# A change to a kernel

A Trainium2 kernel in raw Bass for eight cores. Each change is traced through the code before it is run; then its result is given, and at the end why.

## The inputs

From the reference program:

~~~python
D_MODEL = 1024
BATCH = 8
SEQ = 8192
DEPTH = 1
DEC_BATCH = 16
DEC_SEQ = 4096
PAST_LEN = 128
GRID_W = 64
N_MEM = 256
F_GROUPS = 4
F_GROUP_DIM = 96
F_WIDTH = F_GROUPS * F_GROUP_DIM
NA_HEADS = 6
NA_HEAD_DIM = 64
NA_WIDTH = NA_HEADS * NA_HEAD_DIM
CA_HEADS = 4
CA_HEAD_DIM = 64
CA_WIDTH = CA_HEADS * CA_HEAD_DIM
NA_KH_MAX = 8
NA_KW = 16
NA_QBLK = 16
NA_KBLK = 32
N_BRANCH = 3
IN_SPLITS = (F_WIDTH, F_WIDTH, 3 * NA_WIDTH, NA_WIDTH, CA_WIDTH, CA_WIDTH, N_BRANCH * D_MODEL)
IN_WIDTH = F_WIDTH * 2 + NA_WIDTH * 4 + CA_WIDTH * 2 + N_BRANCH * D_MODEL
EPS = 1e-6
NEG = -1e30
kernel_name = "hybrid_fnet_natten_memory_encoder"
def setup_inputs(seed: int = 0) -> dict:
    key = jax.random.key(seed)
    ks = jax.random.split(key, 16)
    f32 = jnp.float32
    nrm = lambda k, shape, s: jax.random.normal(k, shape, f32) * s
    return {
        "x_prompt": nrm(ks[0], (BATCH, SEQ, D_MODEL), 1.0),
        "x_sample": nrm(ks[1], (DEC_BATCH, DEC_SEQ, D_MODEL), 1.0),
        "mem_prompt": nrm(ks[2], (BATCH, N_MEM, D_MODEL), 1.0),
        "mem_sample": nrm(ks[3], (DEC_BATCH, N_MEM, D_MODEL), 1.0),
        "g_norm": 1.0 + nrm(ks[4], (DEPTH, D_MODEL), 0.02),
        "w_in": nrm(ks[5], (DEPTH, D_MODEL, IN_WIDTH), D_MODEL ** -0.5),
        "na_rpb": nrm(ks[6], (DEPTH, NA_HEADS, 2 * NA_KH_MAX - 1, 2 * NA_KW - 1), 0.1),
        "g_mem": 1.0 + nrm(ks[7], (DEPTH, D_MODEL), 0.02),
        "w_mem_kv": nrm(ks[8], (DEPTH, D_MODEL, 2 * CA_WIDTH), D_MODEL ** -0.5),
        "w_f_out": nrm(ks[9], (DEPTH, F_WIDTH, D_MODEL), F_WIDTH ** -0.5),
        "w_na_out": nrm(ks[10], (DEPTH, NA_WIDTH, D_MODEL), NA_WIDTH ** -0.5),
        "w_ca_out": nrm(ks[11], (DEPTH, CA_WIDTH, D_MODEL), CA_WIDTH ** -0.5),
        "w_out": nrm(ks[12], (DEPTH, D_MODEL, D_MODEL), D_MODEL ** -0.5),
        "g_final": 1.0 + nrm(ks[13], (D_MODEL,), 0.02),
    }
~~~

## The kernel

This version passes the check below. Parts that the changes do not touch are left out, as marked.

~~~python
import numpy as np
from contextlib import ExitStack
import concourse.bass as bass
import concourse.mybir as mybir
from concourse.bass_utils import run_bass_kernel_spmd
F32 = mybir.dt.float32
BF16 = mybir.dt.bfloat16
AF = mybir.ActivationFunctionType
ALU = mybir.AluOpType
D = 1024
EPS = 1e-6
NCORES = 8
GM_OFF = 2432
SLACK = 4.0
# ... lines 15 to 20 stand in the diff
    def __len__(self):
        return len(self.a)
    def push(self, x):
        a = self.a
        a.append(x)
        i = len(a) - 1
        while i > 0:
            p = (i - 1) >> 1
            if a[p] <= x:
# ... lines 30 to 52 left out
class Pool:
    def __init__(self, name, aps, psum=False, fifo=False):
        self.name = name
        self.aps = aps
        self.psum = psum
        self.fifo = fifo
        self.free = [(0.0, i) for i in range(len(aps))]
        self.prev = [[] for _ in aps]
        self.waiting = []
        self.nseq = 0
        self.nextseq = 0
        self.raw = set()
class Tile:
    __slots__ = ('pool', 'buf', 'seq', 'w', 'r', 'users', 'left', 'fin', 'free_t', 'prev', 'ap', 'sem', 'want')
    def __init__(self, pool=None, ap=None, sem=None):
        self.pool = pool
        self.ap = ap
        self.buf = None
        self.w = []
        self.r = []
        self.users = []
        self.left = 0
        self.fin = 0.0
        self.free_t = 0.0
        self.prev = []
        self.sem = sem
        self.seq = 0
        self.want = None
        if pool is not None:
            self.seq = pool.nseq
            pool.nseq += 1
    @property
    def a(self):
        return self.ap if self.pool is None else self.pool.aps[self.buf]
class Unit:
# ... lines 88 to 94 stand in the diff
        self.es = es
        self.psem = {e: es.enter_context(nc.semaphore('prog_' + e)) for e in ['pe', 'act', 'dve', 'pool']}
        self.dsem = {}
        self.units = []
        self.hint = 0.0
    def hop(self, a, b):
        if a.sem is not None:
            return 0.1
        if a.eng == b.eng:
            return 0.0 if a.eng == 'pe' else 0.07
        return 0.27 if a.eng == 'pe' else 0.14
    def op(self, eng, fns, cost, reads=(), writes=(), adds=(), alloc=(), after=(), dma=None, nbytes=0, hint=None, mode=0):
        u = Unit()
        u.mode = mode
        uid = len(self.units)
        deps = set(after)
        for t in reads:
            deps.update(t.w)
            if t.pool is not None and t.pool.psum:
                deps.update(t.r)
        for t in writes:
            deps.update(t.w)
            deps.update(t.r)
        deps.discard(uid)
        tiles = []
        for t in list(reads) + list(writes) + list(adds) + list(alloc):
            if t not in tiles:
                tiles.append(t)
        for t in reads:
            t.r.append(uid)
        for t in writes:
            t.w = [uid]
            t.r = []
        for t in adds:
            t.w.append(uid)
        for t in tiles:
            t.users.append(uid)
        u.eng = eng
        u.fns = fns if isinstance(fns, list) else [fns]
        u.deps = deps
        u.cost = cost
        u.sem = dma
        u.nbytes = nbytes
        u.hint = self.hint if hint is None else hint
        u.tiles = tiles
        u.writes = list(writes) + list(adds)
        u.users = []
        u.fin = None
        u.done = False
        self.units.append(u)
        return uid
    def dma(self, eng, out, in_, nbytes, sem, reads=(), writes=(), adds=(), after=(), hint=None):
        fn = lambda e, out=out, in_=in_: e.dma_start(out=out(), in_=in_())
        return self.op(eng, fn, 0.0, reads=reads, writes=writes, adds=adds, after=after, dma=sem, nbytes=nbytes, hint=hint)
# ... lines 149 to 159 left out
    def _order(self):
# ... lines 161 to 169 left out
        for i in range(n - 1, -1, -1):
# ... lines 171 to 176 left out
            if u.sem is not None:
# ... lines 178 to 191 left out
        while left:
# ... lines 193 to 221 left out
            late = 0.0
# ... lines 223 to 225 left out
            for t in need:
# ... lines 227 to 237 left out
                if t in u.writes and f[0] > late:
                    late = f[0]
# ... lines 240 to 242 left out
            for t in u.writes:
                if t.pool is not None and t.buf is not None and t.free_t > late:
                    late = t.free_t
# ... lines 246 to 259 left out
            if u.sem is not None:
# ... lines 261 to 303 left out
    def emit(self):
# ... lines 305 to 308 left out
        for u in U:
            if u.sem is not None:
                name, t = u.sem
                u.sem = name if t is None else '%s_%d' % (name, t.buf)
                if u.sem not in self.dsem:
                    self.dsem[u.sem] = self.es.enter_context(nc.semaphore('d_' + u.sem))
# ... lines 315 to 317 left out
        for e in self.ENG:
            for i in order[e]:
                u = U[i]
                if u.sem is not None:
# ... lines 322 to 327 left out
        for e in self.ENG:
            L = lists[e]
            wd = {}
            for i in order[e]:
# ... lines 332 to 342 left out
                for k, v in need.items():
# ... lines 344 to 347 left out
                    L.append(lambda en, sem=sem, v=v: en.wait_ge(sem, v))
                for fn in u.fns[:-1]:
                    L.append(fn)
                if u.sem is not None:
                    sem = self.dsem[u.sem]
                    L.append(lambda en, fn=u.fns[-1], sem=sem: fn(en).then_inc(sem, 16))
                else:
                    sem = self.psem[e]
                    L.append(lambda en, fn=u.fns[-1], sem=sem: fn(en).then_inc(sem, 1))
            for k, v in list(cnt.items()) + list(dcnt.items()):
                if v > 0 and wd.get(k, 0) < v:
                    wd[k] = v
                    sem = self.psem[k] if k in self.psem else self.dsem[k]
                    L.append(lambda en, sem=sem, v=v: en.wait_ge(sem, v))
# ... lines 362 to 382 left out
def c_act(n):
    return 0.172 + n / 1200.0
def c_dve(n, per=1.0):
    return 0.155 + n / (960.0 * per)
def c_mm(n):
    return max(n, 62) / 2400.0 + 0.0025
# ... lines 389 to 392 left out
def _consts():
# ... lines 394 to 398 left out
    for kind, L, nb in (('p', 128, 1), ('s', 64, 2)):
        H = L // 2 + 1
        N = 64 * L
        r = np.arange(L)
        sc = 1.0 / np.sqrt(96.0 * N)
# ... lines 404 to 449 left out
def build_nc():
    nc = bass.Bass("TRN2", target_bir_lowering=False)
    dt_in = lambda name, shape: nc.dram_tensor(name, list(shape), F32, kind="ExternalInput").ap()
    xp = dt_in("xp", [8192, D])
    xs = dt_in("xs", [2, 4096, D])
    mem = dt_in("mem", [3, 256, D])
# ... lines 456 to 458 left out
    w_1 = dt_in("w_1", [128, 8 * 384])
    w_a = dt_in("w_a", [128, 8 * 2432])
    w_b = dt_in("w_b", [128, 8 * 3072])
    w_kv = dt_in("w_kv", [128, 8 * 512])
    w_y = dt_in("w_y", [128, 8 * D])
    w_o = dt_in("w_o", [128, 8 * D])
    cst = {k: dt_in("c_" + k, v.shape) for k, v in _consts().items()}
    ebd = dt_in("eb", [128, 6 * 14 * 64])
    yp = nc.dram_tensor("yp", [8192, D], F32, kind="ExternalOutput").ap()
    ys = nc.dram_tensor("ys", [2, 4096, D], F32, kind="ExternalOutput").ap()
    yT = nc.dram_tensor("yT", [385, 16384], BF16).ap()
    kmd = nc.dram_tensor("kmd", [3, 128, 512], BF16).ap()
    vmd = nc.dram_tensor("vmd", [3, 128, 520], BF16).ap()
    with ExitStack() as es:
        T = Trk(nc, es)
        def at(name, off, shape, dt):
            return nc.alloc_sbuf_tensor_at(name, list(shape), dt, offset=BASE + off)
        places = []
        def size(shape, dt):
            return int(np.prod(shape[1:])) * (2 if dt == BF16 else 4)
        def static(name, off, shape, dt):
            places.append((name, off, size(shape, dt)))
            return Tile(ap=at(name, off, shape, dt)[:], sem=name)
        def pool(name, offs, shape, dt, **k):
            for o in offs:
                places.append((name, o, size(shape, dt)))
            return Pool(name, [at('%s_%d' % (name, i), o, shape, dt)[:] for i, o in enumerate(offs)], **k)
        pair_t = [es.enter_context(nc.psum_tensor("pp%d" % i, [128, 1024], F32)) for i in range(2)]
        banks = [p[:, i * 512:(i + 1) * 512] for p in pair_t for i in range(2)]
        banks += [es.enter_context(nc.psum_tensor("ps%d" % i, [128, 512], F32))[:] for i in range(4)]
        PS = Pool('ps', banks, psum=True)
# ... lines 490 to 504 stand in the diff
            o = sm[0]
            sm[0] += (nbytes + 31) // 32 * 32
            return static(name, o, shape, dt)
        ident = small('ident', 256, [128, 128], BF16)
        gn_t = small('gn_t', 32, [128, 8], F32)
        gmm_t = small('gmm_t', 32, [128, 8], F32)
# ... lines 511 to 516 stand in the diff
        o = o_Y
        Wf1 = static('Wf1', o, [128, 8, 384], BF16); o += 6144
        cs96 = static('cs96', o, [96, 98], BF16); o += 224
        WFT = pool('WfT', [o, o + 1024], [96, 4, 128], BF16); o += 2048
        Wkv = static('Wkv', o, [128, 8, 512], BF16); o += 8192
        MT = pool('memT', [o, o + 4096], [128, 8, 256], BF16); o += 8192
# ... lines 523 to 534 stand in the diff
            return 'act' if cp_ctr[0] % 2 else 'dve'
        def uids_of(*names):
            out = []
            for i, u in enumerate(T.units):
                for t in u.tiles:
                    if (t.pool is not None and t.pool.name in names) or (t.pool is None and t.sem in names):
                        out.append(i)
                        break
            return out
        known = {}
        def users_at(off, n):
            key = (frozenset(x[0] for x in places if x[1] < off + n and off < x[1] + x[2]), len(T.units))
# ... lines 547 to 549 left out
        def later(name, off, shape, dt):
            return Tile(pool2(name, [off], shape, dt))
        def pool2(name, offs, shape, dt, **k):
            used = [users_at(o, size(shape, dt)) for o in offs]
            p = pool(name, offs, shape, dt, **k)
            for i in range(len(offs)):
                T.occupy(p, i, used[i])
            return p
        def load_cast(X1, parts, src, pre):
            spans, o = [], 0
            for tl, ap, w, sc, sct in parts:
                spans.append((o, o + w, tl, ap, sc, sct))
                o += w
            for p0 in range(0, o, 2048):
                p1 = min(o, p0 + 2048)
                pre()
                s = Tile(X1)
                T.dma('sp', lambda s=s, p0=p0, p1=p1: s.a[:, 16:16 + p1 - p0], lambda p0=p0, p1=p1: src[:, p0:p1], (p1 - p0) * 512, (X1.name, s), writes=[s])
                for a0, a1, tl, ap, sc, sct in spans:
                    c0, c1 = max(a0, p0), min(a1, p1)
# ... lines 570 to 578 stand in the diff
            for i in range(len(p.aps)):
                t0 = Tile(p)
                t0.want = i
                p.raw.add(i)
                T.op('pool', lambda e, t0=t0: fn(e, t0), 0.3, writes=[t0], hint=hint)
        def transpose_h(xn, hT, eng, dst_ap=None, adds=()):
            b = bank()
            bv = lambda: b.a.bitcast(BF16).rearrange("p (k t) -> p k t", k=8)
            T.op('pe', [lambda e, k=k: e.transpose(out=bv()[:, k, :], in_=xn.a[:, k * 128:(k + 1) * 128], identity=ident.a) for k in range(8)],
                 8 * c_mm(128), reads=[xn, ident], writes=[b], alloc=[hT])
            dst = (lambda: hT.a) if dst_ap is None else dst_ap
            if eng == 'act':
                T.op('act', lambda e: e.activation(out=dst(), in_=bv(), func=AF.Copy), c_act(1024), reads=[b], adds=[hT])
            else:
                T.op('dve', lambda e: e.tensor_copy(out=dst(), in_=bv()), c_dve(1024, 2.0), reads=[b], adds=[hT])
        def transpose_dma(dst, dst_ap, src, src_ap, nbytes, sem):
            T.op('sp', lambda e: e.dma_start_transpose(out=dst_ap(), in_=src_ap()), 0.0, reads=[src], writes=[dst], dma=(sem, dst), nbytes=2 * nbytes)
        T.hint = -100.0
        T.op('dve', lambda e: e.memset(mh.a, -0.5), 0.1, writes=[mh])
        T.dma('sp', lambda: gn_t.a, lambda: gn[:, :], 4096, ('gn', None), writes=[gn_t])
# ... lines 599 to 607 stand in the diff
            bv = lambda b=b: b.a.bitcast(BF16).rearrange("p (k t) -> p k t", k=8)
            T.op('pe', [lambda e, k=k, g=g, bv=bv: e.transpose(out=bv()[0:96, g, :], in_=Wf1.a[:, k, g * 96:(g + 1) * 96], identity=ident.a) for g in range(4)],
                 4 * c_mm(128), reads=[Wf1, ident], writes=[b], alloc=[wt])
            copy_op(alt(), lambda wt=wt: wt.a, lambda bv=bv: bv()[0:96, 0:4, :], 512, [b], writes=[wt])
            b2 = bank()
            T.op('pe', [lambda e, g=g, wt=wt, b2=b2: e.matmul(b2.a[:, g * 98:(g + 1) * 98], lhsT=wt.a[:, g, :], rhs=cs96.a, start=True, stop=True) for g in range(4)],
                 4 * c_mm(98), reads=[wt, cs96], writes=[b2])
            copy_op(alt(), lambda k=k: Wp.a[:, k, :].rearrange("p (ri g j) -> p g ri j", ri=2, g=4), lambda b2=b2: b2.a[:, 0:392].rearrange("p (g ri j) -> p g ri j", g=4, ri=2), 392, [b2], adds=[Wp])
        T.dma('sp', lambda: sgn.a, lambda: cst['sgn'][:, :], 512, ('sgn', None), writes=[sgn], hint=20.0)
        T.dma('sp', lambda: gmm_t.a, lambda: gmm[:, :], 4096, ('gmm', None), writes=[gmm_t], hint=20.0)
        for k in ('p', 's'):
            T.dma('sp', lambda k=k: f1[k].a.bitcast(F32), lambda k=k: cst['f1_' + k][:, :], 32768, ('f1' + k, None), writes=[f1[k]], hint=60.0)
        def load_R(pool_, kind, hint):
            n = KINDS[kind]['H'] * 128
            R = Tile(pool_)
            T.dma('sp', lambda: R.a[:, 0, 0:n].bitcast(F32), lambda: cst['r_' + kind][:, :], n * 256, ('R' + kind, None), adds=[R], hint=hint)
            T.op('dve', lambda e: e.tensor_scalar(out=R.a[:, 1, 0:n], in0=R.a[:, 0, 0:n], scalar1=sgn.a[:, 0:1], scalar2=None, op0=ALU.mult), c_dve(n, 4.0), reads=[R, sgn], adds=[R], hint=hint)
            return R
# ... lines 626 to 636 stand in the diff
            vt = Tile(VMT)
            for hp in range(2):
                b = bank()
                T.op('pe', [lambda e, k=k, hp=hp, b=b: e.matmul(b.a[:, 0:256], lhsT=Wkv.a[:, k, hp * 128:(hp + 1) * 128], rhs=mt.a[:, k, :], start=(k == 0), stop=(k == 7)) for k in range(8)],
                     8 * c_mm(256), reads=[mt, Wkv], writes=[b], alloc=[kt])
                copy_op('act', lambda hp=hp: kt.a[:, hp, :], lambda b=b: b.a[:, 0:256], 256, [b], adds=[kt])
            T.op('pool', lambda e: e.memset(vt.a[:, :, :, 64:65], 1.0), 0.3, adds=[vt])
            for ck in range(2):
                b = bank()
                T.op('pe', [lambda e, k=k, ck=ck, b=b: e.matmul(b.a[:, 0:256], lhsT=mt.a[:, k, ck * 128:(ck + 1) * 128], rhs=Wkv.a[:, k, 256:512], start=(k == 0), stop=(k == 7)) for k in range(8)],
                     8 * c_mm(256), reads=[mt, Wkv], writes=[b], alloc=[vt])
                copy_op('dve', lambda ck=ck: vt.a[:, ck, :, 0:64], lambda b=b: b.a[:, 0:256].rearrange("p (h d) -> p h d", h=4), 256, [b], adds=[vt])
            T.dma('sp', lambda: kmd[mi], lambda: kt.a.rearrange("p a b -> p (a b)"), 131072, ('kmd%d' % mi, None), reads=[kt], writes=[kmdt[mi]])
            T.dma('sp', lambda: vmd[mi], lambda: vt.a.rearrange("p a b c -> p (a b c)"), 133120, ('vmd%d' % mi, None), reads=[vt], writes=[vmdt[mi]])
        kmdt = [Tile() for _ in range(3)]
        vmdt = [Tile() for _ in range(3)]
        xp_c = xp.rearrange("(r c) d -> r (c d)", c=64)
# ... lines 654 to 687 stand in the diff
            col0 = 0 if kind == 'p' else 8192
            Gs = []
            T.hint = base
            for q in range(2):
# ... lines 692 to 707 stand in the diff
                        for i in range(nk):
                            k1 = k0 + i
                            both = 0 < k1 < H - 1
                            rv = lambda s, k1=k1: R.a[:, :, (k1 * 2 + s) * 64:(k1 * 2 + s) * 64 + 64]
                            fns.append(lambda e, i=i, k1=k1, b=b, G=G, bb=bb, both=both, rv=rv: e.matmul(b.a[0:98, i * 128:(i + 1) * 128].rearrange("p (d k) -> p d k", d=2), lhsT=G.a[:, bb * L + k1, :], rhs=rv(0), start=True, stop=not both))
# ... lines 713 to 745 stand in the diff
        gf_t = later('gf_t', o_R + 29184, [128, D], F32)
        n = 6 * 14 * 64
# ... lines 748 to 761 stand in the diff
        WinB = [later('WinB%d' % k, o_G + 512 + 6144 * k if k < 4 else o_G + 25088 + 6144 * (k - 4), [128, 3072], BF16) for k in range(8)]
        Wo = later('Wo', o_Y + 16384, [128, 8, D], BF16)
        Wf = later('Wf', o_Y, [128, 3, D], BF16)
        Wn = later('Wn', o_Y + 6144, [128, 3, D], BF16)
        Wc = later('Wc', o_Y + 12288, [128, 2, D], BF16)
        t_W = t_F2 + 30
        T.hint = t_W
        wh = [t_W]
        def step():
            wh[0] += 1.0
# ... lines 772 to 779 stand in the diff
        XE = pool2('xe', [o_XN + 32], [128, D + 1], F32)
        XN = pool2('xn', [o_XN + 4160], [128, D + 1], BF16)
        HT = pool2('hT', [o_XN + 6240 + 2048 * i for i in range(4)], [128, 8, 128], BF16)
        YB = pool2('ybuf', [o_XN + 14432 + 768 * i for i in range(2)], [128, 384], BF16)
        PC = pool2('Pc', [o_XN + 15968], [128, D], BF16)
        QT = pool2('qT', [o_XN + 18016, o_D + 49664, o_R + 15552], [128, 384], BF16)
        P4 = pool2('Pn', [o_R + 1536 * i for i in range(6)], [128, 6, 128], BF16, fifo=True)
        P5 = pool2('P5', [o_R + 9216], [128, 6, 128], BF16)
        VR = pool2('Vr', [o_R + 10752 + 800 * i for i in range(6)], [128, 6, 65], BF16)
        FT = pool2('FT', [o_X + 20544 + 2048 * i for i in range(2)], [128, 3, 128], BF16)
        NT = pool2('NT', [o_X + 21312 + 2048 * i for i in range(2)], [128, 3, 128], BF16)
        CT = pool2('CT', [o_X + 22080 + 2048 * i for i in range(2)], [128, 2, 128], BF16)
        XL = pool2('xl', [o_X + 4128 * i for i in range(2)], [128, D + 1], F32)
        T2 = pool2('th2', [o_X + 8256 + 2048 * i for i in range(4)], [128, 512], F32)
        MG = pool2('mrg', [o_X + 16448], [128, D], BF16)
        MTP = pool2('mT', [o_X + 18496], [128, D], BF16)
        KM = pool2('KmT', [o_KM], [128, 2, 256], BF16)
        VM = pool2('Vm', [o_KM + 1024], [128, 2, 4, 65], BF16)
        init(VR, lambda e, t: e.memset(t.a[:, :, 64:65], 1.0), t_W)
        init(P5, lambda e, t: e.memset(t.a, 0.0), t_W)
# ... lines 800 to 807 left out
        def run_seq(xa, ya, yc0, nt, mi, g0):
# ... lines 809 to 813 left out
            H, K, V = {}, {}, {}
            def front(t):
                x = Tile(XE)
                T.dma('sp', lambda: x.a[:, 0:D], lambda: xa[t * 128:(t + 1) * 128, :], 524288, ('xe', x), writes=[x])
                xn = Tile(XN)
                h = H[t] = Tile(HT)
                ss = rms(x, lambda: x.a, xn, alloc=[h])
# ... lines 821 to 842 left out
            def tile(t):
# ... lines 844 to 855 left out
                for tau in taus:
# ... lines 857 to 863 left out
                    for hp in range(3):
                        for par in range(2):
                            bb = (b0, b1)[par]
                            fns.append(lambda e, hp=hp, par=par, bb=bb, kt=kt, m=m, qo=qo, n1=n1: e.matmul(bb.a[0:m, hp * n1:(hp + 1) * n1], lhsT=kt.a[64 * par:64 * par + 64, hp, 0:m], rhs=q.a[64 * par:64 * par + 64, hp * 128 + qo:hp * 128 + qo + n1], start=True, stop=True))
                    T.op('pe', fns, 6 * 0.0275, reads=[kt, q], writes=[b0, b1], alloc=[P], mode=1)
                    for par in range(2):
                        bb = (b0, b1)[par]
# ... lines 871 to 882 left out
                nk = len(taus)
# ... lines 884 to 898 left out
                for hp in range(2):
                    for ck in range(2):
                        for par in range(2):
                            bb = (b0, b1)[par]
                            fns.append(lambda e, hp=hp, ck=ck, par=par, bb=bb: e.matmul(bb.a[:, (hp * 2 + ck) * 128:(hp * 2 + ck + 1) * 128], lhsT=km.a[64 * par:64 * par + 64, hp, ck * 128:(ck + 1) * 128], rhs=qc.a[64 * par:64 * par + 64, hp * 128:(hp + 1) * 128], start=True, stop=True))
                T.op('pe', fns, 8 * 0.0275, reads=[km, qc], writes=[b0, b1], alloc=[pc], mode=1)
                for par in range(2):
                    bb = (b0, b1)[par]
# ... lines 907 to 924 left out
                xl = Tile(XL)
                T.dma('sp', lambda: xl.a[:, 0:D], lambda: xa[t * 128:(t + 1) * 128, :], 524288, ('xl', xl), writes=[xl])
                mrg = Tile(MG)
                for half in range(2):
                    acc = None
                    for bi, (act_, W_, nkc) in enumerate(((f_, Wf, 3), (n_, Wn, 3), (c_, Wc, 2))):
                        col = bi * 1024 + half * 512
                        t2 = Tile(T2)
                        bg = bank()
                        ug = T.op('pe', mm8(bg, 512, h, col, W=WinB), 8 * c_mm(512), reads=[h] + WinB, writes=[bg], alloc=[t2])
                        T.op('act', lambda e, t2=t2, bg=bg: e.activation(out=t2.a, in_=bg.a, func=AF.Tanh, scale=0.5), c_act(512), reads=[bg], writes=[t2])
                        by = bank()
                        T.op('pe', [lambda e, kc=kc, by=by, act_=act_, W_=W_, half=half, nkc=nkc: e.matmul(by.a, lhsT=act_.a[:, kc, :], rhs=W_.a[:, kc, half * 512:(half + 1) * 512], start=(kc == 0), stop=(kc == nkc - 1)) for kc in range(nkc)],
                             nkc * c_mm(512), reads=[act_, W_], writes=[by], after=[ug])
                        T.op('dve', lambda e, t2=t2, by=by: e.scalar_tensor_tensor(out=t2.a, in0=t2.a, scalar=1.0, in1=by.a, op0=ALU.add, op1=ALU.mult), c_dve(512), reads=[t2, by], writes=[t2])
                        if bi == 0:
                            acc = t2
                        elif bi == 1:
                            T.op('dve', lambda e, t2=t2, acc=acc: e.tensor_tensor(out=acc.a, in0=acc.a, in1=t2.a, op=ALU.add), c_dve(512), reads=[acc, t2], writes=[acc])
                        else:
                            T.op('dve', lambda e, t2=t2, acc=acc, half=half: e.tensor_tensor(out=mrg.a[:, half * 512:(half + 1) * 512], in0=acc.a, in1=t2.a, op=ALU.add), c_dve(512), reads=[acc, t2], adds=[mrg])
                mt = Tile(MTP)
                transpose_dma(mt, lambda: mt.a.rearrange("p (k t) -> p k t", k=8), mrg, lambda: mrg.a, 262144, 'mT')
                for half in range(2):
# ... lines 949 to 955 stand in the diff
                T.dma('pool', lambda: ya[t * 128:(t + 1) * 128, :], lambda: xl.a[:, 0:D], 524288, ('out', xl), reads=[xl])
            for t in range(nt + 3):
                if t < nt:
                    T.hint = t_B + (g0 + t + 1) * T0
                    front(t)
                if t >= 3:
                    T.hint = t_B + (g0 + t - 2) * T0
                    tile(t - 3)
        run_seq(xp, yp, 0, 64, 0, 0)
# ... lines 965 to 1002 left out
~~~

## The check

Each version is built for the chip and then run in the instruction-level simulator with its race detector on. The run must end, and the outputs must be finite and agree with the reference within bounds. A version can fail by a data race, a semaphore race, a deadlock, NaN or inf, wrong values, a read of memory that it has not written, or a refusal by the build. The simulator fills memory that was never written with NaN and refuses most reads of bytes that still belong to an earlier tile. The race detector takes semaphore waits and drains, with what follows from them, as order. Queue order serves between TensorE's matmuls and transposes, except in the row-tile case below; on another engine it does not order a compute instruction's write after an earlier compute instruction's read, whatever the distance. It also counts as data races, when nothing orders them, two engines on one PSUM bank and 32-partition quadrant, reads included; two matmuls from different row tiles of one tiling mode into one bank and quadrant; and two Pool instructions in which different Q7 cores both read or both write the same 16 partitions, the cores being counted from each operand's start partition. A wait on an engine's compute instruction covers its earlier compute instructions. Most reads of SBUF or PSUM bytes last written under another tensor's name are refused, padding included.

## Change 1, to the kernel above

~~~diff
--- before.py
+++ after.py
@@ -15,6 +15,8 @@
 OFF = dict(gf=0, q=384, k=768, v=1152, gna=1536, qca=1920, gca=2176)
 BASE = 16512
 EPSCOL = 32.0 * EPS ** 0.5
+EPS_HI = 0.03173828125
+EPS_LO = (EPSCOL ** 2 - EPS_HI ** 2) ** 0.5
 class Heap:
     def __init__(self):
         self.a = []
@@ -88,7 +90,7 @@
     __slots__ = ('eng', 'fns', 'deps', 'cost', 'sem', 'hint', 'tiles', 'writes', 'nbytes', 'users', 'ndep', 'ready', 'fin', 'done', 'dl', 'mode')
 class Trk:
     ENG = ['pe', 'act', 'dve', 'pool', 'sp']
-    DMA_RATE = 340e3
+    DMA_RATE = 315e3
     DMA_LAT = 2.2
     def __init__(self, nc, es):
         self.nc = nc
@@ -490,15 +492,17 @@
         PAIR = Pool('pair', [p[:] for p in pair_t], psum=True)
         bank = lambda: Tile(PS)
         o_D, o_G, o_X, o_XN, o_HT, o_WP, o_Y, o_R, o_SM = 0, 50176, 100352, 125216, 129312, 137760, 144032, 176800, 210080
-        D_pool = pool('Dsp', [o_D], [128, 196, 2, 64], BF16)
-        G_pool = [pool('G%d' % q, [o_G + q * 25088], [128, 128, 98], BF16) for q in range(2)]
+        D_pool = [pool('Dsp%d' % q, [o_D + 25088 * q], [128, 98, 2, 64], BF16) for q in range(2)]
+        D_all = at('D_all', o_D, [128, 196, 2, 64], BF16)[:]
+        G_pool = [pool('G0', [o_G], [128, 128, 98], BF16), None]
+        MX = pool('mx', [o_G + 25088 + 8288 * i for i in range(3)], [128, 2072], F32)
         Y_pool = pool('Yst', [o_Y], [128, 2, 8192], BF16)
         R_pool = pool('R', [o_R], [128, 2, 65 * 2 * 64], BF16)
-        x_at = [o_X + 8288 * i for i in range(3)] + [o_G + 25088 + 8288 * i for i in range(3)]
-        X1 = pool('x1', x_at, [128, 2072], F32)
-        XN1 = pool('xn1', [o_XN + 2048 * i for i in range(2)], [128, D], BF16)
-        HT1 = pool('h1T', [o_HT + 2048 * i for i in range(3)], [128, 8, 128], BF16)
-        junk = static('junk', o_HT + 6144, [128, D + 1], BF16)
+        x_at = [o_X + 4160 * i for i in range(6)]
+        X1 = pool('x1', x_at, [128, 2066], BF16)
+        XN1 = pool('xn1', [o_XN + 96 + 2048 * i for i in range(2)], [128, D], BF16)
+        HT1 = pool('h1T', [o_HT + 96 + 2048 * i for i in range(3)], [128, 8, 128], BF16)
+        junk = static('junk', o_HT + 6240, [128, D + 2], BF16)
         Wp = static('Wp', o_WP, [128, 8, 392], BF16)
         sm = [o_SM]
         def small(name, nbytes, shape, dt):
@@ -511,6 +515,7 @@
         sgn = small('sgn', 4, [128, 1], F32)
         mh = small('mh', 4, [128, 1], F32)
         SS = Pool('ss', [small('ss%d' % i, 4, [128, 1], F32).ap for i in range(4)])
+        S2 = Pool('ss2', [static('s2%d' % i, o_HT + 8320 + 32 * i, [128, 2], F32).ap for i in range(4)])
         RD = Pool('rden', [small('rd%d' % i, 24, [128, 6], F32).ap for i in range(4)])
         o_KM = sm[0]
         f1 = {k: static('f1_' + k, o_KM + 256 * i, [128, 128], BF16) for i, k in enumerate(('p', 's'))}
@@ -523,12 +528,12 @@
         KMT = pool('kmt', [o, o + 1024], [128, 2, 256], BF16); o += 2048
         VMT = pool('vmt', [o, o + 1056], [128, 2, 4, 65], BF16); o += 2112
         cp_ctr = [0]
-        def copy_op(eng, out, in_, n, reads, writes=(), adds=(), per=1.0, hint=None, scale=None):
+        def copy_op(eng, out, in_, n, reads, writes=(), adds=(), per=1.0, hint=None, scale=None, slow=1.0):
             if eng == 'act':
                 sc = 1.0 if scale is None else scale
-                return T.op('act', lambda e: e.activation(out=out(), in_=in_(), func=AF.Copy, scale=sc), c_act(n), reads=reads, writes=writes, adds=adds, hint=hint)
+                return T.op('act', lambda e: e.activation(out=out(), in_=in_(), func=AF.Copy, scale=sc), slow * c_act(n), reads=reads, writes=writes, adds=adds, hint=hint)
             if scale is None:
-                return T.op('dve', lambda e: e.tensor_copy(out=out(), in_=in_()), c_dve(n, per), reads=reads, writes=writes, adds=adds, hint=hint)
+                return T.op('dve', lambda e: e.tensor_copy(out=out(), in_=in_()), slow * c_dve(n, per), reads=reads, writes=writes, adds=adds, hint=hint)
             return T.op('dve', lambda e: e.tensor_scalar(out=out(), in0=in_(), scalar1=scale, scalar2=None, op0=ALU.mult), c_dve(n, per), reads=reads, writes=writes, adds=adds, hint=hint)
         def alt():
             cp_ctr[0] += 1
@@ -570,9 +575,9 @@
                     if c0 < c1:
                         copy_op(alt(), lambda ap=ap, c0=c0, c1=c1, a0=a0: ap()[:, c0 - a0:c1 - a0], lambda s=s, c0=c0, c1=c1, p0=p0: s.a[:, 16 + c0 - p0:16 + c1 - p0], c1 - c0,
                                 [s] + ([sct] if sct is not None else []), adds=[tl], per=2.0, scale=sc)
-        def rms(x, xv, jk, alloc=()):
+        def rms(x, xv, jk, alloc=(), n=None):
             ss = Tile(SS)
-            T.op('act', lambda e: e.activation(out=jk.a, in_=xv(), func=AF.Square, scale=1.0 / 32, accum_out=ss.a), c_act(1024) + 0.2, reads=[x], writes=[jk, ss], alloc=alloc)
+            T.op('act', lambda e: e.activation(out=jk.a if n is None else jk.a[:, 0:n], in_=xv(), func=AF.Square, scale=1.0 / 32, accum_out=ss.a), c_act(1024) + 0.2, reads=[x], writes=[jk, ss], alloc=alloc)
             T.op('pool', lambda e: e.tensor_tensor(out=ss.a, in0=ss.a, in1=mh.a, op=ALU.pow), 0.62, reads=[ss, mh], writes=[ss])
             return ss
         def init(p, fn, hint=None):
@@ -599,9 +604,10 @@
         T.dma('sp', lambda: ident.a.bitcast(F32), lambda: cst['ident'][:, :], 32768, ('ident', None), writes=[ident])
         T.dma('sp', lambda: cs96.a.bitcast(F32), lambda: cst['cs96'][:, :], 18816, ('cs96', None), writes=[cs96])
         def eps_cols(p, hint):
-            init(p, lambda e, t: [e.memset(t.a[:, 0:16], EPSCOL), e.memset(t.a[:, 2064:2072], EPSCOL)][1], hint)
-        eps_cols(X1, -100.0)
-        load_cast(X1, [(Wf1, lambda k=k: Wf1.a[:, k, :], 384, gn_t.a[:, k:k + 1], gn_t) for k in range(8)], w_1, lambda: None)
+            init(p, lambda e, t: [e.memset(t.a[:, o:o + 1], v) for o, v in ((14, EPS_HI), (15, EPS_LO), (2064, EPS_HI), (2065, EPS_LO))][3], hint)
+        init(MX, lambda e, t: [e.memset(t.a[:, 0:16], EPSCOL), e.memset(t.a[:, 2064:2072], EPSCOL)][1])
+        eps_cols(X1, -90.0)
+        load_cast(MX, [(Wf1, lambda k=k: Wf1.a[:, k, :], 384, gn_t.a[:, k:k + 1], gn_t) for k in range(8)], w_1, lambda: None)
         for k in range(8):
             b = bank()
             wt = Tile(WFT)
@@ -626,11 +632,11 @@
         def memory(mi, hint):
             T.hint = hint
             mt = Tile(MT)
-            x = Tile(X1)
-            T.dma('sp', lambda: x.a[:, 16:2064], lambda: mem[mi].rearrange("(p two) d -> p (two d)", two=2), 1048576, ('x1', x), writes=[x])
+            x = Tile(MX)
+            T.dma('sp', lambda: x.a[:, 16:2064], lambda: mem[mi].rearrange("(p two) d -> p (two d)", two=2), 1048576, ('mx', x), writes=[x])
             for i in range(2):
                 xn = Tile(XN1)
-                ss = rms(x, lambda i=i: x.a[:, 15 + 1025 * i:1040 + 1025 * i], junk)
+                ss = rms(x, lambda i=i: x.a[:, 15 + 1025 * i:1040 + 1025 * i], junk, n=D + 1)
                 T.op('dve', lambda e, xn=xn, ss=ss, i=i: e.tensor_scalar(out=xn.a, in0=x.a[:, 16 + D * i:16 + D * i + D], scalar1=ss.a, scalar2=None, op0=ALU.mult), c_dve(1024, 1.7), reads=[x, ss], writes=[xn])
                 transpose_h(xn, mt, 'dve', dst_ap=lambda i=i: mt.a[:, :, i * 128:(i + 1) * 128])
             kt = Tile(KMT)
@@ -654,34 +660,30 @@
         xs_c = xs.rearrange("b (r c) d -> (b r) (c d)", c=64)
         TA = 1.85
         def stage_A(kind, base, X1):
-            Dt = Tile(D_pool)
+            Dt = [Tile(D_pool[q]) for q in range(2)]
             src = xp_c if kind == 'p' else xs_c
             for c in range(64):
                 T.hint = base + (c + 1) * TA
                 half = c % 2
                 if half == 0:
-                    x = Tile(X1)
-                    T.dma('sp', lambda x=x: x.a[:, 16:2064], lambda c=c: src[:, c * D:(c + 2) * D], 1048576, (X1.name, x), writes=[x])
-                xn = Tile(XN1)
-                ss = rms(x, lambda x=x, half=half: x.a[:, 15 + 1025 * half:1040 + 1025 * half], junk)
-                T.op('dve', lambda e, x=x, xn=xn, ss=ss, half=half: e.tensor_scalar(out=xn.a, in0=x.a[:, 16 + D * half:16 + D * half + D], scalar1=ss.a, scalar2=None, op0=ALU.mult), c_dve(1024, 1.7), reads=[x, ss], writes=[xn])
+                    x, ss, pp = Tile(X1), Tile(S2), Tile(PAIR)
+                    T.dma('pool', lambda x=x: x.a[:, 16:2064], lambda c=c: src[:, c * D:(c + 2) * D], 1048576, (X1.name, x), writes=[x])
+                T.op('act', lambda e, x=x, ss=ss, half=half: e.activation(out=junk.a, in_=x.a[:, 14 + 1026 * half:1040 + 1026 * half], func=AF.Square, scale=1.0 / 32, accum_out=ss.a[:, half:half + 1]), c_act(1024) + 0.2, reads=[x], writes=[junk], adds=[ss])
                 h = Tile(HT1)
-                transpose_h(xn, h, 'dve')
-                if half == 0:
-                    pp = Tile(PAIR)
+                bt = bank()
+                bv = lambda bt=bt: bt.a.bitcast(BF16).rearrange("p (k t) -> p k t", k=8)
+                T.op('pe', [lambda e, k=k, x=x, bv=bv, half=half: e.transpose(out=bv()[:, k, :], in_=x.a[:, 16 + D * half + k * 128:16 + D * half + (k + 1) * 128], identity=ident.a) for k in range(8)],
+                     8 * c_mm(128), reads=[x, ident], writes=[bt], alloc=[h])
+                T.op('dve', lambda e, h=h, bv=bv: e.tensor_copy(out=h.a, in_=bv()), 0.69, reads=[bt], writes=[h])
                 T.op('pe', [lambda e, k=k, h=h, pp=pp, half=half: e.matmul(pp.a[:, half * 512:half * 512 + 392], lhsT=h.a[:, k, :], rhs=Wp.a[:, k, :], start=(k == 0), stop=(k == 7)) for k in range(8)],
-                     8 * c_mm(392), reads=[h, Wp], adds=[pp])
+                     8 * c_mm(392), reads=[h, Wp], adds=[pp], alloc=Dt)
                 if half == 1:
-                    eng = 'dve' if (c // 2) % 3 == 0 else 'act'
-                    dst = lambda c=c: Dt.a.rearrange("p j ri c -> p ri j c")[:, :, :, c - 1:c + 1]
-                    srcp = lambda pp=pp: pp.a.rearrange("p (c x) -> p c x", c=2)[:, :, 0:392].rearrange("p c (ri j) -> p ri j c", ri=2)
-                    if eng == 'act':
-                        T.op('act', lambda e, dst=dst, srcp=srcp: e.activation(out=dst(), in_=srcp(), func=AF.Copy), 0.86, reads=[pp], adds=[Dt])
-                    else:
-                        T.op('dve', lambda e, dst=dst, srcp=srcp: e.tensor_copy(out=dst(), in_=srcp()), 0.98, reads=[pp], adds=[Dt])
+                    T.op('pool', lambda e, ss=ss: e.tensor_tensor(out=ss.a, in0=ss.a, in1=mh.a.broadcast_to([128, 2]), op=ALU.pow), 0.75, reads=[mh, ss], writes=[ss])
+                    T.op('dve', lambda e, c=c, pp=pp, ss=ss: e.tensor_tensor(out=D_all.rearrange("p j ri c -> p ri j c")[:, :, :, c - 1:c + 1], in0=pp.a.rearrange("p (c x) -> p c x", c=2)[:, :, 0:392].rearrange("p c (ri j) -> p ri j c", ri=2),
+                                                                            in1=ss.a.unsqueeze(1).unsqueeze(1).broadcast_to([128, 2, 196, 2]), op=ALU.mult), 0.98, reads=[pp, ss], adds=Dt)
             return Dt
         ydt = {'p': Tile(), 's': Tile()}
-        def stage_F(kind, Dt, R, base):
+        def stage_F(kind, Dt, R, base, late, spread):
             L, H = KINDS[kind]['L'], KINDS[kind]['H']
             nb = 128 // L
             S = 64 * L
@@ -692,16 +694,20 @@
                 G = Tile(G_pool[q])
                 Gs.append(G)
                 for c0 in range(0, 98, 4):
+                    T.hint += 0.4
                     nch = min(4, 98 - c0)
                     b = bank()
-                    T.op('pe', [lambda e, i=i, c0=c0, q=q, b=b: e.matmul(b.a[:, i * 128:(i + 1) * 128], lhsT=Dt.a[:, q * 98 + c0 + i, :, :].rearrange("p ri c -> p (ri c)"), rhs=f1[kind].a, start=True, stop=True) for i in range(nch)],
-                         nch * c_mm(128), reads=[Dt, f1[kind]], writes=[b], alloc=[G])
+                    T.op('pe', [lambda e, i=i, c0=c0, q=q, b=b: e.matmul(b.a[:, i * 128:(i + 1) * 128], lhsT=Dt[q].a[:, c0 + i, :, :].rearrange("p ri c -> p (ri c)"), rhs=f1[kind].a, start=True, stop=True) for i in range(nch)],
+                         nch * c_mm(128), reads=[Dt[q], f1[kind]], writes=[b], alloc=[G])
                     copy_op(alt(), lambda G=G, c0=c0, nch=nch: G.a[:, :, c0:c0 + nch], lambda b=b, nch=nch: b.a[:, 0:nch * 128].rearrange("p (c k) -> p k c", c=nch), nch * 128, [b], adds=[G])
             for q in range(2):
                 G = Gs[q]
-                Y = Tile(Y_pool)
+                Y = Tile(Y_pool) if nb == 1 else None
                 for bb in range(nb):
+                    if nb == 2:
+                        Y = Tile(YS)
                     for k0 in range(0, H, 4):
+                        T.hint = late + spread * (q + (bb + k0 / H) / nb)
                         nk = min(4, H - k0)
                         b = bank()
                         fns = []
@@ -713,33 +719,36 @@
                             if both:
                                 fns.append(lambda e, i=i, k1=k1, b=b, G=G, bb=bb, rv=rv: e.matmul(b.a[0:98, i * 128:(i + 1) * 128].rearrange("p (d k) -> p d k", d=2), lhsT=G.a[:, bb * L + H + k1 - 1, :], rhs=rv(1), start=False, stop=True))
                         T.op('pe', fns, len(fns) * c_mm(128), reads=[G, R], writes=[b], alloc=[Y])
-                        yv = lambda Y=Y, bb=bb: Y.a[0:98, :, bb * S:(bb + 1) * S].rearrange("p d (k2 k1) -> p d k2 k1", k1=L)
-                        copy_op(alt(), lambda yv=yv, k0=k0, nk=nk: yv()[:, :, :, k0:k0 + nk], lambda b=b, nk=nk: b.a[0:98, 0:nk * 128].rearrange("p (k d q) -> p d q k", k=nk, d=2), nk * 128, [b], adds=[Y])
+                        yv = lambda Y=Y, bb=bb: Y.a[0:98, :, :].rearrange("p d (k2 k1) -> p d k2 k1", k1=L)
+                        copy_op(alt(), lambda yv=yv, k0=k0, nk=nk: yv()[:, :, :, k0:k0 + nk], lambda b=b, nk=nk: b.a[0:98, 0:nk * 128].rearrange("p (k d q) -> p d q k", k=nk, d=2), nk * 128, [b], adds=[Y], slow=1.3)
                         a0, a1 = max(k0, 1), min(k0 + nk, H - 1)
                         if a1 > a0:
                             stop = L - a1
-                            copy_op(alt(), lambda yv=yv, a0=a0, stop=stop: yv()[:, ::-1, ::-1, L - a0:stop:-1], lambda b=b, nk=nk, a0=a0, a1=a1, k0=k0: b.a[0:98, 0:nk * 128].rearrange("p (k d q) -> p d q k", k=nk, d=2)[:, :, :, a0 - k0:a1 - k0], (a1 - a0) * 128, [b], adds=[Y])
-                T.dma('sp', lambda q=q: yT[q * 98:(q + 1) * 98, col0:col0 + 8192], lambda Y=Y: Y.a[0:98, 0, :], 98 * 16384, ('yTd', None), reads=[Y], adds=[ydt[kind]])
-                for gi in range(2):
-                    r0 = 196 + (2 * q + gi) * 47
-                    T.dma('sp', lambda r0=r0: yT[r0:r0 + 48, col0:col0 + 8192], lambda Y=Y, gi=gi: Y.a[1 + 49 * gi:49 + 49 * gi, 1, :], 48 * 16384, ('yTm%d' % gi, None), reads=[Y], writes=[ydt[kind]])
+                            copy_op(alt(), lambda yv=yv, a0=a0, stop=stop: yv()[:, ::-1, ::-1, L - a0:stop:-1], lambda b=b, nk=nk, a0=a0, a1=a1, k0=k0: b.a[0:98, 0:nk * 128].rearrange("p (k d q) -> p d q k", k=nk, d=2)[:, :, :, a0 - k0:a1 - k0], (a1 - a0) * 128, [b], adds=[Y], slow=1.3)
+                    c0 = col0 + bb * S
+                    T.dma('sp', lambda q=q, c0=c0: yT[q * 98:(q + 1) * 98, c0:c0 + S], lambda Y=Y: Y.a[0:98, 0, :], 98 * S * 2, ('yTd', None), reads=[Y], adds=[ydt[kind]])
+                    for gi in range(2):
+                        r0 = 196 + (2 * q + gi) * 47
+                        T.dma('sp', lambda r0=r0, c0=c0: yT[r0:r0 + 48, c0:c0 + S], lambda Y=Y, gi=gi: Y.a[1 + 49 * gi:49 + 49 * gi, 1, :], 48 * S * 2, ('yTm%d' % gi, None), reads=[Y], writes=[ydt[kind]])
         t_F = 64 * TA + 25.0
         Rp = load_R(R_pool, 'p', t_F - 20)
         Dp = stage_A('p', 15.0, X1)
-        T.hint = 120.0
-        load_cast(X1, [(Wkv, lambda k=k: Wkv.a[:, k, :], 512, gmm_t.a[:, k:k + 1], gmm_t) for k in range(8)], w_kv, lambda: None)
+        T.hint = 70.0
+        load_cast(MX, [(Wkv, lambda k=k: Wkv.a[:, k, :], 512, gmm_t.a[:, k:k + 1], gmm_t) for k in range(8)], w_kv, lambda: None)
         for mi in range(3):
-            memory(mi, 130.0 + 12 * mi)
+            memory(mi, 85.0 + 14 * mi)
         early = [Wf1, cs96, Wkv]
         pools0 = {}
+        G_pool[1] = pool2('G1', [o_G + 25088], [128, 128, 98], BF16)
         T.occupy(Y_pool, 0, uids_of('Wf1', 'cs96', 'Wkv', 'WfT', 'memT', 'kmt', 'vmt'))
-        stage_F('p', Dp, Rp, t_F + 45)
+        stage_F('p', Dp, Rp, t_F + 10, t_F + 60, 40)
         RS_pool = pool('Rs', [o_R], [128, 2, 33 * 2 * 64], BF16)
         T.occupy(RS_pool, 0, uids_of('R'))
         Rs = load_R(RS_pool, 's', t_F + 100)
-        X2 = pool2('x2', x_at, [128, 2072], F32)
+        X2 = pool2('x2', x_at, [128, 2066], BF16)
+        MX2 = pool2('mx2', [o_G + 25088 + 8288 * i for i in range(3)], [128, 2072], F32)
         eps_cols(X2, t_F)
-        Ds = stage_A('s', t_F + 15, X2)
+        Ds = stage_A('s', t_F + 5, X2)
         t_F2 = t_F + 15 + 64 * TA
         Tful = later('Tful', o_R + 16896, [128, 6, 14, 64], BF16)
         Tm2 = later('Tm2', o_R + 27648, [128, 6, 2, 64], BF16)
@@ -748,14 +757,15 @@
         T.hint = t_F + 130
         T.dma('sp', lambda: gf_t.a, lambda: gfin[:, :], 524288, ('gf', None), writes=[gf_t])
         for o in range(0, n, 1792):
-            s = Tile(X2)
-            T.dma('sp', lambda s=s: s.a[:, 16:1808], lambda o=o: ebd[:, o:o + 1792], 917504, ('x2', s), writes=[s])
+            s = Tile(MX2)
+            T.dma('sp', lambda s=s: s.a[:, 16:1808], lambda o=o: ebd[:, o:o + 1792], 917504, ('mx2', s), writes=[s])
             T.op('act', lambda e, s=s, o=o: e.activation(out=Tful.a.rearrange("p h j q -> p (h j q)")[:, o:o + 1792], in_=s.a[:, 16:1808], func=AF.Exp), c_act(1792), reads=[s], adds=[Tful])
         T.op('dve', lambda e: e.tensor_copy(out=Tm2.a, in_=Tful.a[:, :, 10:12, :]), c_dve(768, 2.0), reads=[Tful], writes=[Tm2])
         T.op('dve', lambda e: e.memset(Tm2.a[0:64, :, 1, :], 0.0), 0.4, writes=[Tm2])
         STG = pool2('stg', [o_X + 8288 * i for i in range(3)], [128, 2072], F32)
         G_pool[1] = pool2('G1s', [o_G + 25088], [128, 128, 98], BF16)
-        stage_F('s', Ds, Rs, t_F2 + 45)
+        YS = pool2('YS', [o_Y, o_Y + 16384], [128, 2, 4096], BF16)
+        stage_F('s', Ds, Rs, t_F2 - 40, t_F2 - 0, 5.0)
         for i in range(4):
             T.occupy(PS, i, uids_of('pair'))
         WinA = [later('WinA%d' % k, o_D + 4864 * k, [128, 2432], BF16) for k in range(8)]
@@ -772,8 +782,11 @@
             T.hint = wh[0]
         load_cast(STG, [(WinA[k], lambda k=k: WinA[k].a, 2432, gn_t.a[:, k:k + 1], gn_t) for k in range(8)], w_a, step)
         load_cast(STG, [(WinB[k], lambda k=k: WinB[k].a, 3072, gn_t.a[:, k:k + 1], gn_t) for k in range(8)], w_b, step)
-        load_cast(STG, [(t, lambda t=t, k=k: t.a[:, k, :], D, 0.5, None) for t, n in ((Wf, 3), (Wn, 3), (Wc, 2)) for k in range(n)], w_y, step)
-        load_cast(STG, [(Wo, lambda k=k: Wo.a[:, k, :], D, 0.5, None) for k in range(8)], w_o, step)
+        for W, wd, o, n in ((Wf, w_y, 0, 3), (Wn, w_y, 3, 3), (Wc, w_y, 6, 2), (Wo, w_o, 0, 8)):
+            for k in range(0, n, 2):
+                step()
+                m = min(2, n - k)
+                T.dma('pool', lambda W=W, k=k, m=m: W.a[:, k:k + m, :].rearrange("p k d -> p (k d)"), lambda wd=wd, o=o, k=k, m=m: wd[:, (o + k) * D:(o + k + m) * D], m * 524288, (W.pool.name, None), adds=[W])
         KT = pool2('kT', [o_D + 38912 + 768 * i for i in range(6)], [128, 3, 128], BF16)
         TH = pool2('th', [o_D + 43520 + 1536 * i for i in range(3)], [128, 384], F32)
         AB = pool2('act_b', [o_D + 48128 + 768 * i for i in range(2)], [128, 384], BF16)
@@ -949,7 +962,7 @@
                     ob = bank()
                     T.op('pe', [lambda e, k=k, half=half, ob=ob: e.matmul(ob.a, lhsT=mt.a[:, k * 128:(k + 1) * 128], rhs=Wo.a[:, k, half * 512:(half + 1) * 512], start=(k == 0), stop=(k == 7)) for k in range(8)],
                          8 * c_mm(512), reads=[mt, Wo], writes=[ob])
-                    T.op('dve', lambda e, half=half, ob=ob: e.tensor_tensor(out=xl.a[:, half * 512:(half + 1) * 512], in0=xl.a[:, half * 512:(half + 1) * 512], in1=ob.a, op=ALU.add), c_dve(512), reads=[xl, ob], writes=[xl])
+                    T.op('dve', lambda e, half=half, ob=ob: e.scalar_tensor_tensor(out=xl.a[:, half * 512:(half + 1) * 512], in0=ob.a, scalar=0.25, in1=xl.a[:, half * 512:(half + 1) * 512], op0=ALU.mult, op1=ALU.add), c_dve(512), reads=[xl, ob], writes=[xl])
                 jk = Tile(XN)
                 ss = rms(xl, lambda: xl.a, jk)
                 T.op('dve', lambda e: e.scalar_tensor_tensor(out=xl.a[:, 0:D], in0=xl.a[:, 0:D], scalar=ss.a, in1=gf_t.a, op0=ALU.mult, op1=ALU.mult), c_dve(1024) + 0.07, reads=[xl, ss, gf_t], writes=[xl])
~~~

### Trace

**Step 1, hunks in order.**
1. Constants `EPS_HI`, `EPS_LO`. `DMA_RATE` is a scheduling estimate.
2. `Dsp` splits into `Dsp0`, `Dsp1` and gains `D_all` over the same bytes. `G1` is created later; `MX` takes its place. `X1` becomes six bf16 slots; `XN1`, `HT1`, `junk` move by 96.
3. `S2`, four [128, 2] slots at `o_HT + 8320`.
4. `copy_op` gets `slow`, `rms` gets `n`.
5. `eps_cols` writes four single columns. `MX` serves `w_1`, `w_kv` and memory.
6. `stage_A`: casting DMA on the Pool queue, raw x transposed, scale applied on leaving PSUM through `D_all`.
7. `stage_F`: reads `Dt[q].a`, and `YS` in two halves for kind 's'.
8. `MX2` for `ebd`; G1 and X2 remade.
9. `Wf`, `Wn`, `Wc`, `Wo` loaded by casting DMAs; factor 0.25 in the last add.

**Step 2, space from `o_X` to `o_WP`.** Slot 5 of `X1` starts at 100352 + 20800 = 121152 and holds 2066 × 2 = 4132 bytes, ending at 125284. `XN1` starts at 125216 + 96 = 125312 and ends at 129408, where `HT1` starts; that ends at 135552, where `junk` starts; 1026 × 2 puts its end at 137604. `S2` starts at 137632, its last slot ending at 137736, below `o_WP` = 137760. `MX` ends at `o_G` + 25088 + 24864 = `o_G` + 49952, inside the region of 50176. No overlap here.

**Step 3, epsilon columns.** Half 0 squares columns 14 to 1039, half 1 columns 1040 to 2065: 1026 each, as wide as `junk`. Columns 14, 15, 2064, 2065 come from the memsets, 16 to 2063 from the DMA. `EPS_HI` is 65/2048, exact in bf16; the two squares sum to `EPSCOL` squared. The increment rides on the fourth memset (`[3]`), and a wait on it covers the three before. `MX` rows use 15 to 1039 and 1040 to 2064 with `n=D + 1`, inside columns set by its own init and the DMA. Values hold.

**Step 4, the casting loads.** `T.dma('pool', ...)` moves F32 DRAM into a BF16 tile. The Trainium skill (DMA: Bandwidth & Descriptors) ties a cast to DMAs issued from GpSimd, which is the queue used. The weight loads use the same queue. For `Wf` (3 chunks) k = 0 has m = 2 and k = 2 has m = 1, both under one semaphore; a reader depends on every `adds`, so the needed value is the total of 32. That is legal.

**Step 5, scale and drain in `stage_A`.** Is the new multiply legal? `in0` is PSUM, `in1` is the SBUF `ss` broadcast with zero steps, so there is one PSUM tensor input. At c = 1 the ACT squares for both halves are in `ss` (`adds=[ss]`), the Pool `pow` has `reads=[mh, ss], writes=[ss]`, and the DVE multiply reads `[pp, ss]`. The chain is complete, and the innermost index c picks the matching statistic.

**Step 6, who writes what `stage_F` reads?** The writer is the DVE multiply, with output
`D_all.rearrange("p j ri c -> p ri j c")[:, :, :, c - 1:c + 1]`.
Its tensor is `D_all = at('D_all', o_D, [128, 196, 2, 64], BF16)[:]`, a separate `alloc_sbuf_tensor_at` named `D_all`. First trip: c = 1 writes columns 0 and 1 of all 196 j. Middle: c = 33 writes 32 and 33. Last: c = 63 writes 62 and 63. After 32 trips the whole 50176 bytes are last written under `D_all`.

The reader is the PE matmul in `stage_F`, with
`lhsT=Dt[q].a[:, c0 + i, :, :]`.
`Dt[q]` is `Tile(D_pool[q])`, and `.a` returns `self.pool.aps[self.buf]`, the access pattern of the tensor `Dsp0_0` or `Dsp1_0`, made by `at('%s_%d' % (name, i), ...)` at `o_D` or `o_D + 25088`.

Are the addresses equal? For q = 1, c0 = 0, i = 0 the reader starts at 25088; in `D_all` j = 98 lies at 98 × 2 × 64 × 2 = 25088. The addresses agree, so the numbers would be right and the dependency is tracked through `adds=Dt`.

Does any line write under the name `Dsp0_0`? The tile appears in `alloc=Dt` on the matmul (no write), in `adds=Dt` on the multiply (which writes `D_all`), and in `reads=[Dt[q], f1[kind]]`. No printed write goes through `Dsp0` or `Dsp1`. The old code wrote `Dt.a` and read `Dt.a`, one tensor. The check refuses most reads of bytes last written under another tensor's name. The first matmul of `stage_F('p', ...)`, q = 0, c0 = 0, i = 0, reads bytes of `Dsp0_0` last written as `D_all`. Every schedule meets this.

**Step 7, `S2` under later tiles.** `S2` sits at `o_XN` + 12416, and HT slot 3 covers `o_XN` + 12384 to 14432. `users_at` finds names from `places`, which hold `s20` to `s23`, while the pool is `ss2`, so its users are not found by name. The slot does overlap `junk` (4 bytes) and `Wp`, so ACT squares and PE matmuls are waited for, but the last DVE multiply is not named. A front in phase B loads XE only after all x2 users; if its normalising step, in lines left out, runs on DVE behind that multiply, the transposes' wait covers it. This is a possible race, much later than step 6.

**Step 8, `YS` and shared `yTd`.** Two halves could put two `yTd` DMAs in flight on one semaphore. `yTm0` has `writes=[ydt]`, so SP waits on the first `yTd` before it; the second follows if SP keeps that order, which the unseen `_order` decides. `YS` is 2 × 4096 × 2 = 16384 bytes, two fitting in 32768, and S = 4096 matches the `yv` view. No certain fault.

**Step 9, scaling at the end.** Formerly 0.5 in the branch weights and 0.5 in `Wo`; now `scalar=0.25` on `ob` before `xl` is added. The products agree, and only `ob` is in PSUM.

**Step 10, weighing.** Spaces, casts, epsilon and scaling close. Step 7 is possible only, and late. Step 6 is certain and comes first: the opening matmul of the first `stage_F` reads `Dsp0_0` bytes that only `D_all` has written. The forecast is a refused read at that point, before any output exists.

Verdict before the run: it reads memory that it has not written, or goes out of bounds (chance of passing: 9 in 100).

### Result

The version read memory that it had not written, or went out of bounds.

~~~text
RuntimeError: Attempt to read data for sbuf tensor Dsp0_0_43 (id: 6) accessed memory that's potentially conflicting with
  - D_all_45 (line 477, 
~~~

## Trying a fix

Step 6 found this fault: the reader `Dsp0_0_43` is the first `lhsT=Dt[q].a` operand, and the conflicting `D_all_45` is the multiply's output; the message is cut after line 477. The repair reads through `D_all`, the only name that spans both halves. Step 7's pool `ss2`, listed in `places` as `s20` to `s23`, gets one name.

~~~diff
--- before.py
+++ after.py
@@ -516,5 +516,5 @@
         mh = small('mh', 4, [128, 1], F32)
         SS = Pool('ss', [small('ss%d' % i, 4, [128, 1], F32).ap for i in range(4)])
-        S2 = Pool('ss2', [static('s2%d' % i, o_HT + 8320 + 32 * i, [128, 2], F32).ap for i in range(4)])
+        S2 = pool('ss2', [o_HT + 8320 + 32 * i for i in range(4)], [128, 2], F32)
         RD = Pool('rden', [small('rd%d' % i, 24, [128, 6], F32).ap for i in range(4)])
         o_KM = sm[0]
@@ -698,5 +698,5 @@
                     nch = min(4, 98 - c0)
                     b = bank()
-                    T.op('pe', [lambda e, i=i, c0=c0, q=q, b=b: e.matmul(b.a[:, i * 128:(i + 1) * 128], lhsT=Dt[q].a[:, c0 + i, :, :].rearrange("p ri c -> p (ri c)"), rhs=f1[kind].a, start=True, stop=True) for i in range(nch)],
+                    T.op('pe', [lambda e, i=i, c0=c0, q=q, b=b: e.matmul(b.a[:, i * 128:(i + 1) * 128], lhsT=D_all[:, q * 98 + c0 + i, :, :].rearrange("p ri c -> p (ri c)"), rhs=f1[kind].a, start=True, stop=True) for i in range(nch)],
                          nch * c_mm(128), reads=[Dt[q], f1[kind]], writes=[b], alloc=[G])
                     copy_op(alt(), lambda G=G, c0=c0, nch=nch: G.a[:, :, c0:c0 + nch], lambda b=b, nch=nch: b.a[:, 0:nch * 128].rearrange("p (c k) -> p k c", c=nch), nch * 128, [b], adds=[G])
~~~

Writer and reader now name one tensor, and row q * 98 + c0 + i reaches at most 195, the last of 196. The tiles `Dsp0` and `Dsp1` still carry the order, so each half is released as before. The `ss2` slots keep their offsets and bytes; their users now precede the later tiles above them, which can shift the schedule. What remains is a fault that the early stop hid, such as the shared `yTd` count or the rounding of the casting loads. Chance of passing: 71 in 100.

The patched version failed with a semaphore race.

~~~text
SemaphoreRace: SP (I-63234) waits for semaphore $127 d_yTd >= 48, which can be met by SP (I-63224) (incremented it to 48) and also by SP (I-63227) (incremented it to 64): on hardware the wait may pass after either.
~~~

### A second try, on top of the first

The run shows the first fault gone: no read is refused, and a fault that it hid now stands. Kind 'p' issues two `yTd` DMAs, one per q, bringing `d_yTd` to 32. In kind 's' the first goes to 48 (I-63224) and the second to 64 (I-63227), likely for bb = 0 and bb = 1 of q = 0. The wait for 48 (I-63234) comes after both on SP, likely that of `yTm0` with `writes=[ydt[kind]]` for bb = 0. `_order` evidently put the second transfer ahead, which step 8 left open. The second increment follows neither the wait nor the first increment. The change's two `YS` halves allow this, since `adds` orders no `yTd` after another. A repair can count the overlapping transfers apart. One semaphore per q and bb does so and keeps the overlap. The `yTm` transfers are chained by `writes`.

~~~diff
--- before.py
+++ after.py
@@ -727,5 +727,5 @@
                             copy_op(alt(), lambda yv=yv, a0=a0, stop=stop: yv()[:, ::-1, ::-1, L - a0:stop:-1], lambda b=b, nk=nk, a0=a0, a1=a1, k0=k0: b.a[0:98, 0:nk * 128].rearrange("p (k d q) -> p d q k", k=nk, d=2)[:, :, :, a0 - k0:a1 - k0], (a1 - a0) * 128, [b], adds=[Y], slow=1.3)
                     c0 = col0 + bb * S
-                    T.dma('sp', lambda q=q, c0=c0: yT[q * 98:(q + 1) * 98, c0:c0 + S], lambda Y=Y: Y.a[0:98, 0, :], 98 * S * 2, ('yTd', None), reads=[Y], adds=[ydt[kind]])
+                    T.dma('sp', lambda q=q, c0=c0: yT[q * 98:(q + 1) * 98, c0:c0 + S], lambda Y=Y: Y.a[0:98, 0, :], 98 * S * 2, ('yTd%d' % (2 * q + bb), None), reads=[Y], adds=[ydt[kind]])
                     for gi in range(2):
                         r0 = 196 + (2 * q + gi) * 47
~~~

Within one kind each `yTd` semaphore now gains 16 once, so no transfer can fill another's count. Kinds 'p' and 's' share two of the four, but the 's' tiles lie on bytes of `Yst`, whose users come first. Three semaphores are added; the message shows index 127, so room is likely. The order of instructions should stay, as names set no cost. A later fault in the second phase, or a value out of bounds, is the remaining risk. Chance of passing: 80 in 100.

The patched version passed the check.

The run confirms that both faults are gone in the simulator; the patched version was not run on a chip. For the first fault the edit changes only the name that the read goes through, at the same addresses and with the same waits, so it satisfies the check and nothing more. The second is cured: the transfers that overlapped no longer share a count. It gives up no overlap, only three more semaphores. The `ss2` edit was not tested alone, so step 7's race stays unproven. Which transfers the wait concerned, and what `_order` did, were guesses at left-out lines.

## Why change 1 failed

The check refuses most reads of bytes last written under another tensor's name. Before the change, stage A wrote `Dt.a` and `stage_F` read `Dt.a`, one tensor. By the code a chip would have read the right data here: the addresses agree and the matmul already waits for every write in `adds=Dt`.

The second rule is about counts. For a wait for at least a count, an increment that the wait did not count is safe when it is ordered after the wait, or after the increments that the wait counted. Before the change, one `Y_pool` buffer protected these lines: the next `Y` could not be filled until every transfer out of the last one had ended, so two `yTd` transfers were never in flight together. `YS` has two buffers, and `adds` puts no edge between two `yTd` transfers.

On a chip this one could matter. The Trainium skill (DMA: Bandwidth & Descriptors) says that with two DMAs in flight on one semaphore, the later one's engine completions can fill the count before the earlier one has landed.

The trace in hindsight. The forecast was right about the first stop. Step 6 decided it, naming the writer `D_all`, the reader `Dsp0_0` and the first `stage_F` that meets them. The sums in steps 2, 3 and 6 recount correctly.

Step 7 leaned on left-out lines and on the unprinted rest of `users_at`. The patched version lists the `S2` slots as `ss2`, so their users are found; the run of the failing version stopped too early to show whether the race was there.

Step 8 saw the shared `yTd` semaphore and its two halves but left the order to the unseen `_order` and closed with no certain fault. The first try's run then failed on that semaphore. Step 10 lists step 7 as the only open point, so step 8 should have stood beside it.

To carry over. When a change lays a whole-region view over pools that already own those bytes, check that the writes and the reads go through one tensor; equal addresses and tracked dependencies do not satisfy a checker that follows names. When it splits one buffer into two, check each semaphore that the single buffer had kept to one transfer at a time.
